# A change to a kernel

A Trainium2 kernel in Tile. Each change is traced through the code before it is run; then its result is given, and at the end why.

## The inputs

From the reference program:

~~~python
D_MODEL = 1024
BATCH = 1
SEQ = 512
DEPTH = 1
CHUNK = 64
GMLP_GROUPS = 8
GMLP_GROUP_DIM = 64
GMLP_WIDTH = GMLP_GROUPS * GMLP_GROUP_DIM
GMLP_BLOCK = 128
DIFF_HEADS = 8
DIFF_QK_DIM = 64
DIFF_V_DIM = 2 * DIFF_QK_DIM
DIFF_QK_WIDTH = DIFF_HEADS * 2 * DIFF_QK_DIM
DIFF_WIDTH = DIFF_HEADS * DIFF_V_DIM
Q_BLOCK = 128
N_GROUPS = 4
EXPERTS_PER_GROUP = 8
N_EXPERTS = N_GROUPS * EXPERTS_PER_GROUP
EXPERT_TOPK = 2
EXPERT_HIDDEN = 512
DISPATCH_BLOCK = 256
ALPHA = (2.0 * DEPTH) ** 0.25
BETA = (8.0 * DEPTH) ** -0.25
LN_EPS = 1e-5
RMS_EPS = 1e-5
OFF_U = 0
OFF_V = OFF_U + GMLP_WIDTH
OFF_Q = OFF_V + GMLP_WIDTH
OFF_K = OFF_Q + DIFF_QK_WIDTH
OFF_VAL = OFF_K + DIFF_QK_WIDTH
OFF_GA = OFF_VAL + DIFF_WIDTH
OFF_GB = OFF_GA + D_MODEL
IN_WIDTH = OFF_GB + D_MODEL
kernel_name = 'hybrid_gmlp_diffattn_hmoe_deepnorm'
~~~

The reference program's inputs, by name, type and shape:

~~~text
x: float32 [1, 512, 1024]
w_in: float32 [1, 1024, 6144]
b_in: float32 [1, 6144]
sg_ln_g: float32 [1, 512]
sg_ln_b: float32 [1, 512]
sg_w: float32 [1, 8, 128, 128]
sg_b: float32 [1, 8, 128]
w_branch_a: float32 [1, 512, 1024]
lam_q1: float32 [1, 64]
lam_k1: float32 [1, 64]
lam_q2: float32 [1, 64]
lam_k2: float32 [1, 64]
subln_g: float32 [1, 128]
w_branch_b: float32 [1, 1024, 1024]
w_out: float32 [1, 1024, 1024]
ln1_g: float32 [1, 1024]
ln1_b: float32 [1, 1024]
w_group: float32 [1, 1024, 4]
b_group: float32 [1, 4]
w_expert: float32 [1, 1024, 32]
b_expert: float32 [1, 32]
w_gate: float32 [1, 32, 1024, 512]
w_up: float32 [1, 32, 1024, 512]
w_down: float32 [1, 32, 512, 1024]
ln2_g: float32 [1, 1024]
ln2_b: float32 [1, 1024]
~~~

## The kernel

This version passes the check below. Parts that the changes do not touch are left out, as marked.

~~~python
import math
from contextlib import ExitStack
import concourse.bass as bass
import concourse.tile as tile
from concourse import mybir
from concourse.bass import ds
from concourse._compat import with_exitstack
F32 = mybir.dt.float32
F32R = mybir.dt.float32r
BF = mybir.dt.bfloat16
F16 = mybir.dt.float16
I32 = mybir.dt.int32
U32 = mybir.dt.uint32
AF = mybir.ActivationFunctionType
OP = mybir.AluOpType
AX = mybir.AxisListType.X
PS = bass.MemoryType.PSUM
T = 512
D = 1024
NT = 4
HEADS = 8
E = 32
FF = 512
CAP = 64
ALPHA = 2.0 ** 0.25
# ... lines 26 to 32 stand in the diff
def dram(ap, offset, dims):
    return bass.AP(tensor=ap.tensor, offset=ap.offset + offset, ap=dims)
@with_exitstack
def hybrid_block(ctx: ExitStack, tc: tile.TileContext, x, w_in, b_in, sg_ln_g, sg_ln_b, sg_w, sg_b,
                 w_branch_a, lam_q1, lam_k1, lam_q2, lam_k2, subln_g, w_branch_b, w_out,
                 ln1_g, ln1_b, w_group, b_group, w_expert, b_expert, w_gate, w_up, w_down,
# ... lines 39 to 41 left out
    V, S, G, P = nc.vector, nc.scalar, nc.gpsimd, nc.tensor
    psum = ctx.enter_context(tc.tile_pool(name="psum", bufs=1, space=PS))
    def bank(tag):
        return psum.tile([128, 512], F32, name="ps_" + tag, tag=tag, bufs=4)
# ... lines 46 to 48 left out
    const = ctx.enter_context(tc.tile_pool(name="const", bufs=1, side="left"))
    ident = const.tile([128, 128], F32, name="ident")
    G.memset(ident, 0.0)
    G.affine_select(out=ident, in_=ident, pattern=[[-1, 128]], compare_op=OP.not_equal, fill=1.0,
                    base=0, channel_multiplier=1)
    eps_c = const.tile([128, 1], F32, name="eps_c")
    G.memset(eps_c, EPS)
    def bcast(pool, src, off, n, name, **kw):
# ... lines 57 to 65 stand in the diff
    def slot(tag, dtype=F32, shape=(128, 4, 512)):
        pool = big
        if tag in ("Z0", "Z1", "E0"):
            pool = late
        elif tag in ("E1", "E2"):
            pool = late2
        elif tag in ("E3", "E4"):
            pool = late3
        elif tag[0] == "S":
            pool = sTp
        elif tag[0] == "F":
            pool = rx
        return pool.tile(list(shape), dtype, name="s" + tag, tag=tag)
# ... lines 79 to 86 left out
    def split(src, hi, lo):
        S.copy(hi, src)
        V.tensor_sub(lo, src, hi.bitcast(F32))
# ... lines 90 to 92 left out
    def wload(parts):
        raw = big.tile([128, 2, 512], F32, name="wraw", tag="raw", bufs=2)
        c = 0
        for src, row0, ld, col0, n in parts:
            nc.sync.dma_start(raw[:, :, c:c + n], dram(src, row0 * ld + col0, [[ld, 128], [128 * ld, 2], [1, n]]))
            c += n
        return raw
    def wsplit(raw, nsplit=3):
        w = slot(f"W{wcount[0] % nsplit}", F32R, [128, 2] + list(raw.shape[1:]))
# ... lines 102 to 105 left out
        P.matmul(o, lhsT=lh, rhs=rh, start=first, stop=False)
        P.matmul(o, lhsT=lh, rhs=rl, start=False, stop=False)
        P.matmul(o, lhsT=ll, rhs=rh, start=False, stop=last)
# ... lines 109 to 111 left out
    X = [slot(f"X{i}", F32R) for i in range(4)]
# ... lines 113 to 119 left out
    def transpose_x(d, xs):
        pt = bank("w")
# ... lines 122 to 135 left out
    G.iota(dist, pattern=[[-1, 512]], base=384, channel_multiplier=1, allow_small_or_imprecise_dtypes=True)
# ... lines 137 to 159 left out
    for i, src in enumerate((lam_q1, lam_k1, lam_q2, lam_k2)):
        G.dma_start(lq[:, i, :], dram(src, 0, [[0, 128], [1, 64]]))
    def lambda_value():
        lscr, lsum, lexp = lbuf[:, 256:320], lbuf[:, 320:322], lbuf[:, 322:324]
        for i in range(2):
            V.scalar_tensor_tensor(lscr, lq[:, 2 * i], 1.0, lq[:, 2 * i + 1], op0=OP.mult, op1=OP.mult,
                                   accum_out=lsum[:, i:i + 1])
# ... lines 167 to 173 left out
    for part in (1, 0):
# ... lines 175 to 208 left out
    def start_qk(acc, xs):
# ... lines 210 to 222 left out
        cs = [slice(c * 128, (c + 1) * 128) for c in range(4)]
        for kk in range(2):
# ... lines 225 to 237 left out
    def project_qk(u):
        acc = [bank("acc") for _ in range(4)]
        xs = {}
        for k2 in range(4):
# ... lines 242 to 253 left out
            for c in range(4):
                for kk in range(2):
                    k = 2 * k2 + kk
                    cs = slice(c * 128, (c + 1) * 128)
# ... lines 258 to 264 left out
    def take_qk(u, c, ps):
# ... lines 266 to 272 left out
        S.activation(hi, ps, AF.Identity, bias=b)
# ... lines 274 to 276 left out
        else:
            for i in range(2):
                rows = slice(64 * i, 64 * i + 64)
# ... lines 280 to 287 left out
        for dst, src in moves:
# ... lines 289 to 319 left out
    def head_steps(base, h, QS, K1, K2, vh, vl, at_once=False):
# ... lines 321 to 336 left out
        def exps(qt):
            for c in range(2):
                j = qt * 2 + c
                S.activation(ee[qt][c], ee[qt][c], AF.Exp, bias=small["nmx"][:, j:j + 1], scale=-1.0,
                             accum_out=small["sm"][:, j:j + 1])
# ... lines 342 to 351 left out
        def transposed(g):
            pt = bank("w")
# ... lines 354 to 394 left out
    def mean_squares(o32):
        pm = bank("w")
        for r in range(2):
# ... lines 398 to 400 left out
            for c in range(4):
                P.matmul(pm[32 * c:32 * c + 32, :], lhsT=strip[:, r], rhs=sq[c], start=r == 0, stop=r == 1,
                         skip_group_check=True)
        return pm
    def sublayer_norm(o32, pm):
# ... lines 406 to 410 left out
        G.iota(hw[:, 0].rearrange("p (r c) n -> p r c n", r=2), pattern=[[1, 2], [32, 4], [0, 128]], base=0,
               channel_multiplier=-1, allow_small_or_imprecise_dtypes=True)
# ... lines 413 to 496 left out
    for g in range(2):
        pt = bank("w")
# ... lines 499 to 523 left out
    for g in range(8):
        pm = bank("w")
        gs = slice(g * 64, (g + 1) * 64)
        po = pm[:, :256].rearrange("p (n c) -> p n c", n=4)
        mm3(po, wsT[g // 4][0][:, g % 4], wsT[g // 4][1][:, g % 4], vvh[:, :, gs], vvl[:, :, gs], True, True)
        V.scalar_tensor_tensor(vv[:, :, gs], po, bs[:, g:g + 1], uu[:, :, gs], op0=OP.add, op1=OP.mult)
    for f in range(4):
        pt = bank("w")
        for t in range(NT):
            P.transpose(pt[:, t * 128:(t + 1) * 128], vv[:, t, f * 128:(f + 1) * 128], ident)
        split(pt, *zT[f])
# ... lines 535 to 542 left out
    h = [hp.tile([128, D], F32, name=f"h{t}") for t in range(NT)]
    sTp = mkpool(ctx, "sTp", "left")
    S_ = [slot(f"S{i}", F32R) for i in range(4)]
    sT = [(S_[f // 2][:, 2 * (f % 2)], S_[f // 2][:, 2 * (f % 2) + 1]) for f in range(8)]
    slot("E1")
    slot("E2")
# ... lines 549 to 555 left out
    def big4(i, name, shape=(128, 2, T)):
        return (rp1 if i else rp0).tile(list(shape), F32, name=name, tag=f"t{i}")
    big4(0, "part")
    LA = rq.tile([128, NT, 40], F32, name="LA")
    M8 = rq.tile([128, NT, 2, 8], F32, name="M8")
    wb = rq.tile([128, NT, E], F32, name="wb")
    gx = rq.tile([128, NT, 8], F32, name="gx")
    gw = rq.tile([128, 3, NT], F32, name="gw")
    G.memset(LA, -BIG)
    AHEAD = 21
    ring = ["E0", "E1", "E2", "O0", "O1", "O2", "O3", "Z0", "Z1", "X0", "X1", "X2", "X3", "S0", "S1"]
    chunks, loaded = {}, set()
    def ring_at(i):
# ... lines 569 to 602 stand in the diff
            if tag == "raw":
                held[tag] = [big.tile([128, 2, 512], F32, name="craw", tag="raw", bufs=2) for _ in range(2)]
            elif tag == "F1":
                held[tag] = [slot(tag, F32, (128, 2, 512))]
            else:
                c = whole[tag] = slot(tag, F32, (128, 2, 2, 512))
                held[tag] = [c[:, kk] for kk in range(2)]
        return held[tag]
    def load_half(i, kk):
        if (i, kk) not in loaded:
            loaded.add((i, kk))
            if i not in chunks:
                chunks[i] = [None, None]
            if i == 1:
                chunks[i][kk] = halves(("F1", "raw")[kk])[kk]
            else:
# ... lines 619 to 625 stand in the diff
                loaded.update(((i, 0), (i, 1)))
# ... lines 627 to 640 stand in the diff
            front += [(w_in, k2 * 256, 6144, OFF_GB + 512, 512) for k2 in range(4)]
        front += [(w_branch_b, k2 * 256, 1024, n * 512, 512) for k2 in range(4)]
        front += [(w_branch_a, k2 * 256, 1024, n * 512, 512) for k2 in range(2)]
        front += [(w_in, k2 * 256, 6144, OFF_GA + n * 512, 512) for k2 in range(4)]
    w_out0 = len(front)
    front += [(w_out, (v % 4) * 256, 1024, (v // 4) * 512, 512) for v in range(8)]
    raws, units = {}, {}
    def front_load(i):
        if i < len(front):
            raws[i] = wload([front[i]])
            c = i - w_out0 + 10
            if 5 <= c < 15:
                load_chunks(c, c + 1)
# ... lines 654 to 665 left out
    desc = const.tile([128, 32], F32, name="desc")
    G.iota(desc, pattern=[[-1, 32]], base=32, channel_multiplier=0, allow_small_or_imprecise_dtypes=True)
    eid = const.tile([128, E], F32, name="eid")
    G.iota(eid, pattern=[[1, E]], base=0, channel_multiplier=0, allow_small_or_imprecise_dtypes=True)
    grp = const.tile([128, E], F32, name="grp")
    G.iota(grp.rearrange("p (g e) -> p g e", g=4), pattern=[[1, 4], [0, 8]], base=0, channel_multiplier=0,
           allow_small_or_imprecise_dtypes=True)
    io1 = const.tile([128, CAP], F32, name="io1")
    G.iota(io1, pattern=[[1, CAP]], base=1, channel_multiplier=0, allow_small_or_imprecise_dtypes=True)
    ones_b = const.tile([128, 128], BF, name="ones_b")
    G.memset(ones_b, 1.0)
    tri = const.tile([128, 128], BF, name="tri")
    G.affine_select(out=tri, in_=ones_b, pattern=[[1, 128]], compare_op=OP.is_gt, fill=0.0, base=0,
                    channel_multiplier=-1)
# ... lines 680 to 690 stand in the diff
    nc.sync.dma_start(wr[:, :, 0:32], dram(w_expert, 0, [[32, 128], [128 * 32, 8], [1, 32]]))
    tmp = big4(2, "tmp")[:, 0]
    gbr, ones_f, br = tmp[0:16, 0:128], tmp[:, 128:256], tmp[:, 256:292]
    G.dma_start(gbr[0:8], dram(ln1_g, 0, [[128, 8], [1, 128]]))
    G.dma_start(gbr[8:16], dram(ln1_b, 0, [[128, 8], [1, 128]]))
    G.dma_start(br[:, 32:36], dram(b_group, 0, [[0, 128], [1, 4]]))
    G.dma_start(br[:, 0:32], dram(b_expert, 0, [[0, 128], [1, 32]]))
    G.memset(ones_f, 1.0)
    rc_ = rq.tile([128, 36], F32, name="rc")
    gbx = const.tile([128, 3, 8], F32, name="gbx")
    gbc = rq.tile([128, 2, 8], F32, name="gbc")
    for i, src in ((0, ln1_g), (2, ln1_b)):
        G.dma_start(gbx[:, i], dram(src, 0, [[4, 128], [512, 2], [1, 4]]))
    def fold_router():
        pgb = bank("w")
        P.transpose(pgb[:, :16], gbr, ident[:16, :16])
        V.tensor_copy(gbc, pgb[:, 0:16].rearrange("p (a b) -> p a b", a=2))
        V.tensor_scalar(gbx[:, 1], gbx[:, 0], 1.0 / HSCALE, None, op0=OP.mult)
        V.tensor_tensor(wr[:, :, 36:72], wr[:, :, 0:36], gbc[:, 1, :, None].to_broadcast([128, 8, 36]), op=OP.mult)
        V.tensor_tensor(wr[:, :, 0:36], wr[:, :, 0:36], gbc[:, 0, :, None].to_broadcast([128, 8, 36]), op=OP.mult)
    def router_sums():
# ... lines 712 to 716 left out
        V.scalar_tensor_tensor(wc, psc[:, None, 0:36].to_broadcast([128, 8, 36]), -1.0 / D, wc, op0=OP.mult, op1=OP.add)
    def fm_product(us, rhs, tag, done=None, between={}):
        acc = [bank(tag) for _ in range(4)]
        for k2, u in enumerate(us):
            hi, lo = u if isinstance(u, tuple) else front_unit(u)
            for c in range(4):
                cs = slice(c * 128, (c + 1) * 128)
                for kk in range(2):
                    k = 2 * k2 + kk
# ... lines 726 to 732 left out
    def branches(n, between):
        part = [big4(c, f"part{c}") for c in range(2)]
        pc = [part[c // 2][:, c % 2] for c in range(4)]
        at = 11 * n
# ... lines 737 to 759 left out
    first = branches(0, {(0, 1): fold_router, (1, 1): router_sums})
# ... lines 761 to 780 left out
        for i, src in enumerate((ln1_g, ln1_b)):
# ... lines 782 to 786 left out
        for kk in range(2):
# ... lines 788 to 791 left out
        V.scalar_tensor_tensor(hn, hn, ALPHA, acc[t], op0=OP.mult, op1=OP.add)
    def stats(n, t):
        V.bn_stats(st1[t][:, n], h[t][:, n * 512:(n + 1) * 512])
    def transposes(n, t):
        pt = bank("acc")
        for i in range(4):
            P.transpose(pt[:, i * 128:(i + 1) * 128], h[t][:, n * 512 + i * 128:n * 512 + (i + 1) * 128], ident)
        if n:
            hT = rx.tile([128, 4, 128], F32, name="hT1")
        else:
            if t % 2 == 0:
                hTs[t // 2] = big4(0, "hT", (128, 2, 4, 128))
            hT = hTs[t // 2][:, t % 2]
        S.copy(hT, pt.rearrange("p (a b) -> p a b", a=4))
        return hT
    def logits_mm(n, t):
        pl = bank("acc")
        if n:
            P.matmul(pl[:, :36], lhsT=ident, rhs=LA[:, t, :36], start=True, stop=False)
# ... lines 811 to 816 left out
    def choose(t, pl, rstd):
        L, m8, o1 = LA[:, t], M8[:, t], O1[:, t]
        V.scalar_tensor_tensor(L[:, :36], pl[:, :36], rstd, rc_, op0=OP.mult, op1=OP.add)
        if "L" in dbg:
            nc.sync.dma_start(dbg["L"][t], L[:, :36])
        i8 = rq.tile([128, 2, 8], U32, name="i8", bufs=2)
        M = rq.tile([128, E], F32, name="M", bufs=2)
        V.max(out=m8[:, 0], in_=L[:, 32:40])
        V.max_index(out=i8[:, 0], in_max=m8[:, 0], in_values=L[:, 32:40])
        V.tensor_scalar(M, grp, i8[:, 0, 0:1], -BIG, op0=OP.not_equal, op1=OP.mult)
        V.tensor_add(M, M, L[:, 0:32])
        V.max(out=m8[:, 1], in_=M)
        V.max_index(out=i8[:, 1], in_max=m8[:, 1], in_values=M)
        V.tensor_scalar(o1, eid, i8[:, 1, 0:1], None, op0=OP.is_equal)
        V.scalar_tensor_tensor(sel[:, t], eid, i8[:, 1, 1:2], o1, op0=OP.is_equal, op1=OP.add)
    def rank_mm(t):
        pr = bank("acc")
        for s in range(t):
            P.matmul(pr[:, :E], lhsT=ones_b, rhs=sel[:, s], start=s == 0, stop=False)
        P.matmul(pr[:, :E], lhsT=tri, rhs=sel[:, t], start=t == 0, stop=True)
        return pr
    def rank(t, pr):
        V.scalar_tensor_tensor(RS[:, t], pr[:, :E], 1.0, sel[:, t], op0=OP.add, op1=OP.mult)
        V.tensor_tensor(oh0[:, t].rearrange("p (e s) -> p e s", e=2), io1[:, None, :].to_broadcast([128, 2, CAP]),
                        RS[:, t, 0:2, None].to_broadcast([128, 2, CAP]), op=OP.is_equal)
# ... lines 842 to 858 stand in the diff
        V.tensor_tensor(gx[:, :, 0:4], LA[:, :, 32:36], M8[:, :, 0, 0:1].to_broadcast([128, NT, 4]), op=OP.subtract)
        V.tensor_sub(gx[:, :, 4:5], M8[:, :, 1, 1:2], M8[:, :, 1, 0:1])
        S.activation(gx[:, :, 0:5], gx[:, :, 0:5], AF.Exp)
        S.activation(warm, eps_c, AF.Silu)
    def gate_weights():
        gs, w1, w2 = [gw[:, i] for i in range(3)]
        V.tensor_reduce(gs, gx[:, :, 0:4], axis=AX, op=OP.add)
        ex = gx[:, :, 4]
        V.scalar_tensor_tensor(w1, ex, 1.0, gs, op0=OP.add, op1=OP.mult)
        V.reciprocal(w1, w1)
        V.tensor_mul(w2, w1, ex)
        V.tensor_sub(wb, sel, O1)
# ... lines 871 to 883 stand in the diff
        V.bn_aggr(mvs[t], st1[t])
        rstds[t] = rq.tile([128, 1], F32, name="l1rstd", bufs=2)
        S.activation(rstds[t], mvs[t][:, 1:2], AF.Sqrt, bias=eps_c)
    def inverse1(t):
        V.reciprocal(rstds[t], rstds[t])
    def norm1(t):
        nb = rq.tile([128, 1], F32, name="l1nb", bufs=2)
        V.tensor_scalar(nb, mvs[t][:, 0:1], rstds[t], -1.0, op0=OP.mult, op1=OP.mult)
        S.activation(h[t], h[t], AF.Identity, bias=nb, scale=rstds[t])
    with tc.manual_schedule():
        S.activation(warm, eps_c, AF.Sqrt)
        load_chunks(0, 1)
# ... lines 896 to 914 left out
        load_chunks(15, 17)
        load_half(1, 1)
        load_lgb(0)
        load_chunks(17, 18)
# ... lines 919 to 921 left out
        for t in range(NT):
# ... lines 923 to 934 left out
            if t == 2:
                oh0 = rx.tile([128, NT, CAP * 2], F32, name="oh0")
# ... lines 937 to 941 left out
        load_chunks(18, 22)
        t = NT - 1
        pg = [bank("w"), bank("w")]
        hT1[t] = transposes(1, t)
        norm1(t)
        gather0_mm(pg, 0)
# ... lines 948 to 950 left out
        gather0_mm(pg, 1)
        gather0_mm(pg, 2, range(4))
        rank_of(t)
        gather0_mm(pg, 2, range(4, 8))
        gather0_mm(pg, 3)
        xe = evacuate(pg, True)
# ... lines 957 to 974 stand in the diff
        gate_weights()
    assert len(ring) + 1 == AHEAD
    p4.close()
    late3 = mkpool(ctx, "late3", "right")
    slot("E3")
    slot("E4")
    mw = mkpool(ctx, "mw", "left")
    HS = [late3.tile([128, 4, D], F16, name=f"hs{i}", tag=f"E{3 + i}") for i in range(2)]
    hs = {}
    y = h
    for tag in ("ohi", "olo"):
        mw.tile([128, 512], F32, name=tag, tag=tag)
    for i in range(2):
        mw.tile([128, NT, 2, CAP], F16, name="oh", tag="oh", bufs=2)
    def part_block(v, d):
        return v[:, d % 4 * 256 + d // 4 * 128:d % 4 * 256 + d // 4 * 128 + 128]
    def split_h(t):
# ... lines 992 to 994 left out
        S.activation(ha, hp, AF.Copy, scale=HSCALE)
        V.scalar_tensor_tensor(hb, hp, HSCALE, ha, op0=OP.mult, op1=OP.subtract)
    load_lgb(1)
    def scale_h(eng, t, n):
        cs = slice(n * 512, (n + 1) * 512)
# ... lines 1000 to 1008 stand in the diff
            for t in range(NT):
                for j in range(2):
                    P.matmul(pg[d // 4][:, (d % 4) * 128:(d % 4 + 1) * 128], lhsT=part_block(hs[t][j], d),
                             rhs=ohf[:, t], start=d % 4 == 0 and t == 0 and j == 0, stop=t == NT - 1 and j == 1,
# ... lines 1013 to 1025 stand in the diff
        V.tensor_scalar(ohT, tok1, tid, None, op0=OP.is_equal)
        return ohT
    def glu(pg, pu, scale=1.0 / WSCALE):
        sl = mw.tile([128, FF], F32, name="sl", tag="olo")
        S.activation(sl, pg, AF.Silu)
        V.scalar_tensor_tensor(sl, sl, scale, pu, op0=OP.mult, op1=OP.mult)
        return sl
    def glu_transpose(sl, tag="w", hT=None, wide=True):
        pt = bank(tag)
        for f in range(4):
            P.transpose(pt[:, f * 128:(f + 1) * 128], sl[:, f::4] if wide else sl[:, f * 128:(f + 1) * 128], ident)
        if hT is None:
            hT = mv.tile([128, 4, 128], F32, name="hT", tag="xh")
        S.copy(hT, pt.rearrange("p (a b) -> p a b", a=4))
        return hT
    def down_mm(p, n, hT, ks=range(4), po=None):
# ... lines 1042 to 1050 stand in the diff
        po = down_mm(p, n, hT)
        oh = mw.tile([128, 512], F32R, name="ohi", tag="ohi")
        ol = mw.tile([128, 512], F32R, name="olo", tag="olo")
        S.activation(oh, po, AF.Copy, scale=ws)
        V.scalar_tensor_tensor(ol, po, ws, oh.bitcast(F32), op0=OP.mult, op1=OP.subtract)
        return oh, ol
    def combine(p, n, ohT, oh, ol):
        pcs = [bank("w") for _ in range(NT)]
        for i, o in enumerate((oh, ol)):
            for t in range(NT):
                P.matmul(pcs[t], lhsT=ohT[:, t * 128:(t + 1) * 128], rhs=o, start=i == 0, stop=i == 1)
        for t in range(NT):
            yn = y[t][:, n * 512:(n + 1) * 512]
# ... lines 1064 to 1078 stand in the diff
                        V.scalar_tensor_tensor(scr, desc, ecur, wov[:, t], op0=OP.is_equal, op1=OP.mult, accum_out=wc)
                        pgu = [bank("acc"), bank("acc")]
                        for d2 in range(2):
                            hx = mw.tile([128, 4, 128], F32, name="hx", tag="ohi")
                            pt = bank("w")
                            for i in range(4):
                                d = 4 * d2 + i
                                for j in range(2):
                                    P.matmul(pt[:, i * 128:(i + 1) * 128], lhsT=part_block(hs[t][j], d),
                                             rhs=identb, start=i == 0 and j == 0, stop=j == 1, skip_group_check=True)
                            for i in range(4):
                                d = 4 * d2 + i
                                V.tensor_scalar(hx[:, i], pt[:, i * 128:(i + 1) * 128], gbx[:, 1, d:d + 1],
                                                gbx[:, 2, d:d + 1], op0=OP.mult, op1=OP.add)
                            for i in range(4):
                                k = 4 * d2 + i
                                for src, o in ((w_gate, pgu[0]), (w_up, pgu[1])):
# ... lines 1096 to 1102 stand in the diff
                        aT = glu_transpose(glu(*pgu, 1.0), hT=mv.tile([128, 4, 128], F32, name="aT", tag="ohT"),
                                           wide=False)
                        for n in range(2):
                            po = bank("acc")
                            for k in range(4):
# ... lines 1108 to 1114 stand in the diff
                            yn = y[t][:, n * 512:(n + 1) * 512]
                            V.scalar_tensor_tensor(yn, po, wc, yn, op0=OP.mult, op1=OP.add)
# ... lines 1117 to 1132 stand in the diff
    def row_parts(row, hi, lo):
        split(row, hi, lo)
        return hi, lo
    def spread(parts, pb, **kw):
        for i in range(2):
            P.matmul(pb, lhsT=ones_r, rhs=parts[i], start=i == 0, stop=i == 1 and not kw, **kw)
    pc = []
    def y_banks():
        pc.extend(bank("w") for _ in range(NT))
        return lambda t: P.matmul(pc[t], lhsT=ident, rhs=y[t][:, 512:], start=True, stop=False, skip_group_check=True)
    def pair(p, gu, ohf, nxt):
        tid, ws = slot_info(p, ohf)
# ... lines 1145 to 1163 stand in the diff
            for t in range(NT):
                scale_h(V, t, 1)
            load_chunks(11 + AHEAD, 12 + AHEAD)
        combine(p, 1, ohT, *o1)
        nx2 = one_hot(p + 2) if p + 2 < NP else None
        if p != OVERFLOW_AFTER:
            gu = gate_up(p + 1, xe, y_banks() if p == NP - 3 else None)
        return gu, nxt, nx2, xe
    def last_pairs(gu, ohf, nxt):
        G.memset(ones_r.bitcast(F32), 1.0)
# ... lines 1174 to 1180 stand in the diff
        for n in range(2):
            v = slot(spare[n], F32R)
            ov[pp[0], n], ov[pp[1], n] = (v[:, 0], v[:, 1]), (v[:, 2], v[:, 3])
        hot = slot(spare[2], F32R)
        hTs = slot(spare[3])
        parts = {}
        for j in range(4):
            places = (ov[pp[j // 2], 0][j % 2], ov[pp[j // 2], 1][j % 2]) if j < 3 else (hot[:, 2], hot[:, 3])
            parts[j] = row_parts(l2[j // 2][0:1, j % 2], *[v[0:1] for v in places])
        ohT, ws, hT = {}, {}, {}
        def expand(p, gu, ohf, filler=()):
            tid, ws[p] = slot_info(p, ohf, "acc")
            sl = glu(*gu)
            for f in filler[:1]:
                f()
            i = p - pp[0]
            hT[p] = glu_transpose(sl, "acc", hTs[:, i].rearrange("p (a b) -> p a b", a=4), wide=False)
            for f in filler[1:]:
                f()
            ohT[p] = hot[:, i]
            V.tensor_scalar(ohT[p], tok1, tid, None, op0=OP.is_equal)
        def split_out(p, n, po, cs):
            oh, ol = [v[:, cs] for v in ov[p, n]]
            S.activation(oh, po[:, cs], AF.Copy, scale=ws[p])
            V.scalar_tensor_tensor(ol, po[:, cs], ws[p], oh.bitcast(F32), op0=OP.mult, op1=OP.subtract)
        pg = []
        def gather_half(d):
            pg.append(bank("acc"))
            gather_mm(pg, nxt, d, d + 4)
        expand(pp[0], gu, ohf, (lambda: gather_half(0), lambda: gather_half(4)))
        xe = evacuate(pg)
        for j in range(3):
            pb = bank("acc")
            spread(parts[j], pb)
            S.copy(l2[j // 2][:, j % 2], pb)
        gu = gate_up(pp[1], xe)
        S.activation(warm2, eps_c, AF.Silu)
        first = down_mm(pp[0], 0, hT[pp[0]], range(1))
# ... lines 1219 to 1227 left out
        def combine1(p, cs, hs=range(2), stop=False):
# ... lines 1229 to 1232 left out
        def columns(po, m):
            p = pp[1]
            cs = slice(m * 128, (m + 1) * 128)
            for k in range(4):
                for j in range(2):
                    P.matmul(po[j * 64:(j + 1) * 64, cs], lhsT=hT[p][:, k, j * 64:(j + 1) * 64],
                             rhs=chunks[where[p, 10 + m // 2]][m % 2][:, j, k * 128:(k + 1) * 128],
                             start=k == 0 and m % 2 == 0, stop=k == 3, skip_group_check=True)
        a, b = pp
        most, rest = slice(0, 256), slice(256, 512)
        split_out(a, 0, down_mm(a, 0, hT[a], range(2, 4), first), full)
        po = down_mm(b, 0, hT[b], range(1))
        combine0(a, (0, 1))
        down_mm(b, 0, hT[b], range(1, 2), po)
        combine0(a, (2, 3))
        split_out(b, 0, down_mm(b, 0, hT[b], range(2, 4), po), full)
        po = down_mm(a, 1, hT[a], range(1))
        combine0(b, (0, 1))
        down_mm(a, 1, hT[a], range(1, 2), po)
        combine0(b, (2, 3))
        split_out(a, 1, down_mm(a, 1, hT[a], range(2, 4), po), full)
        for t in range(NT):
            V.bn_stats(st2[t][:, 0], y[t][:, 0:512])
        po = [bank("acc"), bank("acc")]
        columns(po[0], 0)
        combine1(a, full, (0, ))
        columns(po[0], 1)
        split_out(b, 1, po[0], most)
        combine1(a, full, (1, ))
        columns(po[1], 2)
        combine1(b, most)
        for t in range(NT):
            V.bn_stats(st2[t][:, 1], pc[t][:, most])
        columns(po[1], 3)
        split_out(b, 1, po[1], rest)
        return l2, parts[3], lambda: combine1(b, rest, stop=True)
# ... lines 1269 to 1276 stand in the diff
            V.bn_aggr(mv2[:, t], st2[t])
        def root(t):
            S.activation(sc[:, t, 0:1], mv2[:, t, 1:2], AF.Sqrt, bias=eps_c)
        def scaled(t):
            V.scalar_tensor_tensor(z[:, t], pc[t], mv2[:, t, 0:1], l2[0][:, 1], op0=OP.subtract, op1=OP.mult)
        def inverse(t):
            V.reciprocal(sc[:, t, 0:1], sc[:, t, 0:1])
        def offset(t):
            V.tensor_scalar(sc[:, t, 1:2], mv2[:, t, 0:1], sc[:, t, 0:1], -1.0, op0=OP.mult, op1=OP.mult)
        def diagonal(t):
            S.activation(diag[:, t], ident, AF.Copy, scale=sc[:, t, 0:1])
            P.matmul(pz[t], lhsT=diag[:, t], rhs=z[:, t], start=False, stop=True, skip_group_check=True)
        def store(t, n):
            cs = slice(n * 512, (n + 1) * 512)
            nc.sync.dma_start(out[0, t * 128:(t + 1) * 128, cs], y[t][:, cs])
        def first_pool(t):
            yn = y[t][:, 0:512]
            S.activation(yn, yn, AF.Identity, bias=sc[:, t, 1:2], scale=sc[:, t, 0:1])
            G.tensor_mul(yn, yn, l2[0][:, 0])
            G.tensor_add(yn, yn, l2[1][:, 0])
        def first_dve(t):
            yn = y[t][:, 0:512]
            V.scalar_tensor_tensor(yn, yn, mv2[:, t, 0:1], l2[0][:, 0], op0=OP.subtract, op1=OP.mult)
            V.scalar_tensor_tensor(yn, yn, sc[:, t, 0:1], l2[1][:, 0], op0=OP.mult, op1=OP.add)
        def second(t):
            S.copy(y[t][:, 512:], pz[t])
        def second_dve(t):
            V.scalar_tensor_tensor(y[t][:, 512:], z[:, t], sc[:, t, 0:1], pz[t], op0=OP.mult, op1=OP.add)
        def keep_warm(n):
            for i in range(n):
                P.matmul(pz[3], lhsT=zero_b, rhs=ones_b[:, None, :].to_broadcast([128, 4, 128]), start=False, stop=False,
                         skip_group_check=True)
# ... lines 1309 to 1317 left out
    with tc.manual_schedule():
        load_chunks(0, AHEAD + 7)
        ohf = one_hot(0)
# ... lines 1321 to 1324 left out
        G.iota(tok1, pattern=[[1, T]], base=1, channel_multiplier=0, allow_small_or_imprecise_dtypes=True)
        for p in range(OVERFLOW_AFTER + 1):
            gu, ohf, nxt, xe = pair(p, gu, ohf, nxt)
# ... lines 1328 to 1331 left out
    with tc.manual_schedule():
        gu = gate_up(OVERFLOW_AFTER + 1, xe)
        for p in range(OVERFLOW_AFTER + 1, NP - 2):
            gu, ohf, nxt, xe = pair(p, gu, ohf, nxt)
# ... lines 1336 to 1350 left out
    for i, (shape, dtype) in enumerate(_OUTS):
# ... lines 1352 to 1358 left out
~~~

## The check

Each version is built for the chip and then run in the instruction-level simulator with its race detector on. The run must end, and the outputs must be finite and agree with the reference within bounds. A version can fail by a data race, a semaphore race, a deadlock, NaN or inf, wrong values, a read of memory that it has not written, or a refusal by the build. The simulator fills memory that was never written with NaN and refuses most reads of bytes that still belong to an earlier tile. Tile gives a tile its slot at its first write; tiles of one tag take their slots in the order in which the code first writes them, while other ready work may be reordered; a deadlock over slots is found when the kernel is built. The race detector takes semaphore waits and drains, with what follows from them, as order. Queue order serves between TensorE's matmuls and transposes, except in the row-tile case below; on another engine it does not order a compute instruction's write after an earlier compute instruction's read, whatever the distance. It also counts as data races, when nothing orders them, two engines on one PSUM bank and 32-partition quadrant, reads included; two matmuls from different row tiles of one tiling mode into one bank and quadrant; and two Pool instructions in which different Q7 cores both read or both write the same 16 partitions, the cores being counted from each operand's start partition. A wait on an engine's compute instruction covers its earlier compute instructions. Most reads of SBUF or PSUM bytes last written under another tensor's name are refused, padding included.

## Change 1, to the kernel above

~~~diff
--- before.py
+++ after.py
@@ -26,7 +26,10 @@
 LAM_INIT = 0.8 - 0.6 * math.exp(-0.3 * 0)
 EPS = 1e-5
 BIG = 1e30
-OVERFLOW_AFTER = 12
+FIXED = 6
+PER = [2, 2, 2, 4, 4, 4] + [2] * 7
+PLACE = [sum(PER[:p]) for p in range(len(PER))]
+OVERFLOW_AFTER = 4
 HSCALE, WSCALE = 2.0 ** 10, 2.0 ** 14
 SCRATCH = 1024
 OFF_Q, OFF_K, OFF_VAL, OFF_GA, OFF_GB = 1024, 2048, 3072, 4096, 5120
@@ -57,9 +60,9 @@
         t = pool.tile([128, n], F32, name=name, **kw)
         G.dma_start(t, dram(src, off, [[0, 128], [1, n]]))
         return t
-    RS = const.tile([128, NT, E], F32, name="RS")
+    RW = const.tile([128, NT, 2, E], F32, name="RW")
+    RS, Wm = RW[:, :, 0], RW[:, :, 1]
     O1 = const.tile([128, NT, E], F32, name="O1")
-    Wm = const.tile([128, NT, E], F32, name="Wm")
     def mkpool(stack, name, side):
         return stack.enter_context(tc.tile_pool(name=name, bufs=1, side=side, reuse_waits="tile"))
     big = mkpool(ctx, "big", "right")
@@ -569,34 +572,54 @@
         if i < 22:
             return ring[i - 2]
         return (ring[:10] + ["raw"] + ring[10:])[(i - 22) % AHEAD]
-    NP = E // 2
-    order = [(p, c) for p in range(NP - 2) for c in range(12)]
+    NP = len(PER)
+    order = [(p, c) for p in range(NP - 2) for c in range(6 * PER[p])]
     for cs in ((0, 8), (8, 10), (10, 12)):
         order += [(p, c) for p in (NP - 2, NP - 1) for c in range(*cs)]
     where = {pc: i for i, pc in enumerate(order)}
     def wide(i):
         p, c = order[i]
-        return c < 8 or p < NP - 2
+        return p > 0 and (c < 4 * PER[p] or p < NP - 2)
+    ids = {}
+    def expert(place):
+        if place < FIXED:
+            return slice(place, place + 1)
+        if place not in ids:
+            ids[place] = nc.values_load(
+                cnti[0:1, E + 1 + place:E + 2 + place], engines=[mybir.EngineType.SP], min_val=0, max_val=E - 1,
+                skip_runtime_bounds_check_because="a sum of a one-hot column's products with 0 to 31")
+        return ds(ids[place], 1)
     def chunk_load(dst, i, kk):
         p, c = order[i]
+        n = PER[p]
         if wide(i):
-            e, part = 2 * p + c % 2, c // 2 % 2
-            src = w_down if c >= 8 else (w_gate, w_up)[c // 4]
+            e, part = expert(PLACE[p] + c % n), c // n % 2
+            src = w_down if c >= 4 * n else (w_gate, w_up)[c // (2 * n)]
             dst = dst.rearrange("p k a b -> p (k a b)" if kk is None else "p a b -> p (a b)")
             run = dst.shape[1]
-            at = e * D * FF + (2048 if c >= 8 else 512 * FF) * part + (run * kk if kk else 0)
-            nc.sync.dma_start(dst, dram(src, at, [[4096 if c >= 8 else 2048, 128], [1, run]]))
+            at = run * kk if kk else 0
+            if c >= 4 * n:
+                rows, at = slice(0, FF), at + 2048 * part
+            else:
+                rows = slice(512 * part, 512 * part + 512)
+            nc.sync.dma_start(dst, src[0][e, rows, :].rearrange("o (p i) f -> p (o i f)", i=4)[:, at:at + run])
             return
-        if p < NP - 1 or c < 10:
-            src = dram(w_down, (2 * p * FF + 256 * (c % 2) + 128 * kk) * D + 512 * ((c - 8) // 2),
-                       [[D, 128], [FF * D, 2], [1, 512]])
+        if c < 8:
+            nc.sync.dma_start(dst, dram((w_gate, w_up)[c // 4], (2 * p * D + 256 * (c % 4) + 128 * kk) * FF,
+                                        [[FF, 128], [D * FF, 2], [1, FF]]))
+        elif p == 0:
+            nc.sync.dma_start(dst, dram(w_down, (2 * p * FF + 256 * (c % 2) + 128 * kk) * D + 512 * ((c - 8) // 2),
+                                        [[D, 128], [FF * D, 2], [1, 512]]))
         else:
             for j in range(2):
-                nc.sync.dma_start(dst[:, j].rearrange("p (k c) -> p k c", k=4),
-                                  dram(w_down, (2 * p + j) * FF * D + 512 + 256 * (c - 10) + 128 * kk,
-                                       [[D, 128], [128 * D, 4], [1, 128]]))
-            return
-        nc.sync.dma_start(dst, src)
+                w = w_down[0][expert(PLACE[p] + j)]
+                if p < NP - 1 or c < 10:
+                    r, f = 256 * (c % 2) + 128 * kk, 512 * ((c - 8) // 2)
+                    nc.sync.dma_start(dst[:, j], w[:, r:r + 128, f:f + 512].rearrange("o p f -> p (o f)"))
+                else:
+                    f = 512 + 256 * (c - 10) + 128 * kk
+                    nc.sync.dma_start(dst[:, j].rearrange("p (k c) -> p k c", k=4),
+                                      w[:, :, f:f + 128].rearrange("o (k p) f -> p (o k) f", p=128))
     held, whole = {}, {}
     def halves(tag):
         if tag not in held:
@@ -619,7 +642,7 @@
                 chunks[i][kk] = halves(ring_at(i) if i else "F0")[kk]
             chunk_load(chunks[i][kk], i, kk)
     def load_chunks(i0, i1):
-        for i in range(i0, min(i1, 12 * (E // 2))):
+        for i in range(i0, min(i1, len(order))):
             tag = ring_at(i) if i else "F0"
             if i != 1 and tag != "raw" and wide(i) and i not in chunks:
                 chunks[i] = halves(tag)
@@ -627,14 +650,15 @@
                 chunk_load(whole[tag], i, None)
             for kk in range(2):
                 load_half(i, kk)
-    def chunk(p, r, j, k):
-        if r < 8:
-            return chunks[where[p, r + 2 * (k // 4) + j]][k % 4 // 2][:, k % 2]
+    def chunk(p, m, j, k):
+        n = PER[p]
+        if p == 0:
+            return chunks[where[p, 4 * m + k // 2 if m < 2 else 8 + 2 * (m - 2) + k // 2]][k % 2][:, j]
+        if m < 2:
+            return chunks[where[p, (2 * m + k // 4) * n + j]][k % 4 // 2][:, k % 2]
         if p < NP - 2:
-            return chunks[where[p, 8 + 2 * (k // 2) + j]][k % 2][:, (r - 8) // 2]
-        return chunks[where[p, r + k // 2]][k % 2][:, j]
-    def block(v, d):
-        return v[:, d // 4 * 512 + d % 4:d // 4 * 512 + 512:4]
+            return chunks[where[p, (4 + k // 2) * n + j]][k % 2][:, m - 2]
+        return chunks[where[p, 4 + 2 * m + k // 2]][k % 2][:, j]
     front = [(w_in, k2 * 256, 6144, OFF_GB, 512) for k2 in range(3, 4)]
     for n in range(2):
         if n:
@@ -680,11 +704,15 @@
     sel = const.tile([128, NT, E], BF, name="sel")
     identb = const.tile([128, 128], F16, name="identb")
     V.tensor_copy(identb, ident)
-    aux = const.tile([128, NT, E // 2, 8], F16, name="aux")
+    tno = const.tile([128, NT, 2], F16, name="tno")
     for t in range(NT):
-        G.memset(aux[:, t, :, 1], float(128 * t))
-    G.iota(aux[:, :, :, 0], pattern=[[0, NT], [0, E // 2]], base=1, channel_multiplier=1,
-           allow_small_or_imprecise_dtypes=True)
+        G.memset(tno[:, t, 1:2], float(128 * t))
+    G.iota(tno[:, :, 0], pattern=[[0, NT]], base=1, channel_multiplier=1, allow_small_or_imprecise_dtypes=True)
+    W3 = const.tile([128, NT, E, 3], F16, name="W3")
+    cap = const.tile([128, E], F32, name="cap")
+    for p, n in enumerate(PER):
+        G.memset(cap[:, PLACE[p]:PLACE[p] + n], float(128 // n))
+    cnti = const.tile([1, 2 * E + 1], I32, name="cnti")
     wr = rz.tile([128, 8, 72], F32, name="wr")
     G.memset(wr, 0.0)
     nc.sync.dma_start(wr[:, :, 32:36], dram(w_group, 0, [[4, 128], [512, 8], [1, 4]]))
@@ -842,17 +870,17 @@
     def evacuate(pg, first=False):
         shape = (128, 8, 128)
         xe = big4(0, "xe", shape) if first else mv.tile(list(shape), F32, name="xe", tag="xh")
-        for d in (2, 3, 0, 1, 4, 5, 6, 7) if first else range(8):
+        for d in (3, 4, 0, 5, 1, 6, 2, 7) if first else range(8):
             src = pg[d // 4][:, (d % 4) * 128:(d % 4 + 1) * 128]
-            g, b = gbx[:, 0 if first else 1, d:d + 1], gbx[:, 2, d:d + 1]
-            if d % 2 == 0 if first else d < 4:
+            g, b = [v[:, d:d + 1] for v in ((gbc[:, 0], gbc[:, 1]) if first else (gbx[:, 1], gbx[:, 2]))]
+            if d < 4:
                 S.activation(xe[:, d], src, AF.Identity, bias=b, scale=g)
             else:
                 V.tensor_scalar(xe[:, d], src, g, b, op0=OP.mult, op1=OP.add)
         return xe
     def gather0_mm(pg, t, ds=range(8)):
         for d in ds:
-            P.matmul(pg[d // 4][:, (d % 4) * 128:(d % 4 + 1) * 128], lhsT=block(h[t], d),
+            P.matmul(pg[d // 4][:, (d % 4) * 128:(d % 4 + 1) * 128], lhsT=h[t][:, d * 128:(d + 1) * 128],
                      rhs=oh0[:, t], start=d % 4 == 0 and t == 0, stop=t == NT - 1,
                      skip_group_check=True)
     def gate_exps():
@@ -871,13 +899,14 @@
         V.tensor_mul(wb, wb, w2[:, :, None].to_broadcast([128, NT, E]))
         V.tensor_mul(O1, O1, w1[:, :, None].to_broadcast([128, NT, E]))
         V.tensor_add(Wm, O1, wb)
-        flat = lambda v: v.rearrange("p t e -> p (t e)")
-        ax = aux.rearrange("p t q j -> p (t q) j")[:, :, 2:8].rearrange("p q (e j) -> p q e j", j=3)
-        wv, rv = [flat(v).rearrange("p (q e) -> p q e", e=2) for v in (Wm, wb)]
-        V.tensor_scalar(ax[:, :, :, 0], wv, WSCALE, None, op0=OP.mult)
-        V.scalar_tensor_tensor(rv, wv, WSCALE, ax[:, :, :, 0], op0=OP.mult, op1=OP.subtract)
-        V.tensor_copy(ax[:, :, :, 1], rv)
-        V.tensor_sub(ax[:, :, :, 2], rv, ax[:, :, :, 1])
+        weight_parts(slice(0, FIXED), wb)
+    def weight_parts(places, rest):
+        w, r = Wm[:, :, places], rest[:, :, places]
+        a, b, c = [W3[:, :, places, i] for i in range(3)]
+        V.tensor_scalar(a, w, WSCALE, None, op0=OP.mult)
+        V.scalar_tensor_tensor(r, w, WSCALE, a, op0=OP.mult, op1=OP.subtract)
+        V.tensor_copy(b, r)
+        V.tensor_sub(c, r, b)
     mvs, rstds = {}, {}
     def aggregate1(t):
         mvs[t] = rq.tile([128, 2], F32, name="l1mv", bufs=2)
@@ -957,18 +986,20 @@
         gate_exps()
     def gate_up(p, xe, filler=None):
         pg, pu = bank("acc"), bank("acc")
-        for o, base in ((pg, 0), (pu, 4)):
-            ks = range(8) if p or base else (2, 3, 0, 1, 4, 5, 6, 7)
+        n = PER[p]
+        w = 128 // n
+        for m, o in enumerate((pg, pu)):
+            ks = range(8) if p or m else (3, 4, 5, 0, 1, 6, 2, 7)
             for k in ks:
-                if filler and base and k % 2:
+                if filler and m and k % 2:
                     filler(k // 2)
-                for j in range(2):
-                    P.matmul(o[j * 64:(j + 1) * 64, :], lhsT=xe[:, k, j * 64:(j + 1) * 64],
-                             rhs=chunk(p, base, j, k), start=k == ks[0], stop=k == ks[-1],
+                for j in range(n):
+                    P.matmul(o[j * w:(j + 1) * w, :], lhsT=xe[:, k, j * w:(j + 1) * w],
+                             rhs=chunk(p, m, j, k), start=k == ks[0], stop=k == ks[-1],
                              skip_group_check=True)
         if p:
-            done = where[p, 7] + 1
-            load_chunks(done - 8 + AHEAD, done + AHEAD)
+            done = where[p, 4 * n - 1] + 1
+            load_chunks(done - 4 * n + AHEAD, done + AHEAD)
         return pg, pu
     with tc.manual_schedule():
         gu = gate_up(0, xe)
@@ -1000,9 +1031,11 @@
         eng.scalar_tensor_tensor(y[t][:, cs], h[t][:, cs], ALPHA, lgb[n][:, 0], op0=OP.mult, op1=OP.mult)
         eng.scalar_tensor_tensor(y[t][:, cs], lgb[n][:, 1], ALPHA, y[t][:, cs], op0=OP.mult, op1=OP.add)
     def one_hot(p):
-        oh = mw.tile([128, NT, 2, CAP], F16, name="oh", tag="oh", bufs=2)
-        V.tensor_tensor(oh, io1[:, None, None, :].to_broadcast([128, NT, 2, CAP]),
-                        RS[:, :, 2 * p:2 * p + 2, None].to_broadcast([128, NT, 2, CAP]), op=OP.is_equal)
+        n = PER[p]
+        shape = [128, NT, n, 128 // n]
+        oh = mw.tile(shape, F16, name="oh", tag="oh", bufs=2)
+        V.tensor_tensor(oh, io1[:, None, None, :128 // n].to_broadcast(shape),
+                        RS[:, :, PLACE[p]:PLACE[p] + n, None].to_broadcast(shape), op=OP.is_equal)
         return oh.rearrange("p t e s -> p t (e s)")
     def gather_mm(pg, ohf, d0, d1):
         for d in range(d0, d1):
@@ -1013,13 +1046,19 @@
                              skip_group_check=True)
     def slot_info(p, ohf, tag="w"):
         pi = bank(tag)
+        n = PER[p]
+        w = 128 // n
         for t in range(NT):
-            P.matmul(pi[:, :8], lhsT=ohf[:, t], rhs=aux[:, t, p], start=t == 0, stop=t == NT - 1)
+            P.matmul(pi[:, :2], lhsT=ohf[:, t], rhs=tno[:, t], start=t == 0, stop=t == NT - 1, skip_group_check=True)
+            P.matmul(pi[:, 2:2 + 3 * n], lhsT=ohf[:, t],
+                     rhs=W3[:, t, PLACE[p]:PLACE[p] + n].rearrange("p e j -> p (e j)"), start=False, stop=t == NT - 1,
+                     skip_group_check=True)
         tid = mw.tile([128, 1], F32, name="tid", bufs=2)
         ws = mw.tile([128, 1], F32, name="ws", bufs=2)
         V.tensor_reduce(tid, pi[:, 0:2], axis=AX, op=OP.add)
-        V.tensor_reduce(ws[0:64], pi[0:64, 2:5], axis=AX, op=OP.add)
-        V.tensor_reduce(ws[64:128], pi[64:128, 5:8], axis=AX, op=OP.add)
+        for j in range(n):
+            rows = slice(j * w, (j + 1) * w)
+            V.tensor_reduce(ws[rows], pi[rows, 2 + 3 * j:5 + 3 * j], axis=AX, op=OP.add)
         return tid, ws
     def token_hot(tid):
         ohT = mv.tile([128, T], F32R, name="ohT", tag="ohT")
@@ -1042,9 +1081,10 @@
         if po is None:
             po = bank("acc")
         for k in ks:
-            for j in range(2):
-                P.matmul(po[j * 64:(j + 1) * 64, :], lhsT=hT[:, k, j * 64:(j + 1) * 64],
-                         rhs=chunk(p, 8 + 2 * n, j, k), start=k == 0, stop=k == 3,
+            w = 128 // PER[p]
+            for j in range(PER[p]):
+                P.matmul(po[j * w:(j + 1) * w, :], lhsT=hT[:, k, j * w:(j + 1) * w],
+                         rhs=chunk(p, 2 + n, j, k), start=k == 0, stop=k == 3,
                          skip_group_check=True)
         return po
     def down(p, n, hT, ws):
@@ -1064,15 +1104,19 @@
             V.tensor_add(yn, yn, pcs[t])
     def overflow():
         mx = nc.values_load(cnti[0:1, E:E + 1], min_val=0, max_val=T)
-        with tc.If(mx > CAP):
+        with tc.If(mx > 0):
             wov = O1
-            V.scalar_tensor_tensor(wov, RS, float(CAP), Wm, op0=OP.is_gt, op1=OP.mult)
+            for t in range(NT):
+                V.tensor_tensor(wov[:, t], RS[:, t], cap, op=OP.is_gt)
+                V.tensor_mul(wov[:, t], wov[:, t], Wm[:, t])
             ecur = mw.tile([128, 1], F32, name="ecur")
             V.memset(ecur, float(E + 1))
             with tc.For_i(0, E, 1) as e:
                 V.tensor_scalar(ecur, ecur, -1.0, None, op0=OP.add)
                 ce = nc.values_load(cnti[0:1, ds(e, 1)], min_val=0, max_val=T)
-                with tc.If(ce > CAP):
+                with tc.If(ce > 0):
+                    x = nc.values_load(cnti[0:1, ds(e + (E + 1), 1)], engines=[mybir.EngineType.Pool], min_val=0,
+                                       max_val=E - 1)
                     for t in range(NT):
                         wc = mw.tile([128, 1], F32, name="wc")
                         scr = mw.tile([128, E], F32, name="oscr")
@@ -1096,7 +1140,7 @@
                                     for c in range(2):
                                         cs = slice(c * 256, (c + 1) * 256)
                                         w = mw.tile([128, 1, 256], F32, name="ow")
-                                        G.dma_start(w, src[0][ds(e, 1), :, cs]
+                                        G.dma_start(w, src[0][ds(x, 1), :, cs]
                                                     .rearrange("o (n p i) f -> n i p o f", n=2, i=4)[k // 4][k % 4])
                                         P.matmul(o[:, cs], lhsT=hx[:, i], rhs=w[:, 0],
                                                  start=k == 0 and c == 0, stop=k == 7, skip_group_check=True)
@@ -1108,7 +1152,7 @@
                                 for c in range(2):
                                     cs = slice(n * 512 + c * 256, n * 512 + (c + 1) * 256)
                                     w = mw.tile([128, 1, 256], F32, name="ow")
-                                    G.dma_start(w, w_down[0][ds(e, 1), k * 128:(k + 1) * 128, cs]
+                                    G.dma_start(w, w_down[0][ds(x, 1), k * 128:(k + 1) * 128, cs]
                                                       .rearrange("o p f -> p o f"))
                                     P.matmul(po[:, c * 256:(c + 1) * 256], lhsT=aT[:, k], rhs=w[:, 0],
                                              start=k == 0 and c == 0, stop=k == 3, skip_group_check=True)
@@ -1117,16 +1161,54 @@
     st2 = [mw.tile([128, 3, 6], F32, name=f"st2{t}") for t in range(NT)]
     ones_r = mw.tile([1, 128], F32R, name="ones_r")
     zero_b = mw.tile([128, 128], BF, name="zero_b")
-    cnti = const.tile([1, E + 1], I32, name="cnti")
-    def counts():
+    perm = mw.tile([64, 2, E], F32, name="perm")
+    keys = mw.tile([64, E], F32, name="keys")
+    col = mw.tile([64, 4], F32, name="col")
+    def sort_experts():
+        G.memset(perm, 0.0)
+        G.iota(col[0:32, 0:1], pattern=[[0, 1]], base=0, channel_multiplier=1, allow_small_or_imprecise_dtypes=True)
         pn = bank("w")
         for t in range(NT):
-            P.matmul(pn[:32, :E], lhsT=ones_b[:, :32], rhs=sel[:, t], start=t == 0, stop=t == NT - 1)
-        V.tensor_copy(cnti[:, :E], pn[0:1, :E])
-        V.tensor_reduce(cnti[:, E:E + 1], pn[0:1, :E], axis=AX, op=OP.max)
+            P.matmul(pn[:64, :E], lhsT=ones_b[:, :64], rhs=sel[:, t], start=t == 0, stop=t == NT - 1)
+        pt = bank("w")
+        for t in range(NT):
+            P.transpose(pt[0:64, t * 128:(t + 1) * 128], RW[:, t].rearrange("p a e -> p (a e)"), ident)
+        rwT = mw.tile([128, 512], F32, name="rwT", tag="ohi")
+        S.copy(rwT[0:64], pt[0:64])
+        scr = mw.tile([128, E], F32, name="oscr")
+        V.scalar_tensor_tensor(keys, pn[:64, :E], 32.0, eid[0:64], op0=OP.mult, op1=OP.add)
+        V.tensor_scalar(keys[:, 0:FIXED], eid[0:64, 0:FIXED], -64.0, None, op0=OP.add)
+        for i in (0, 32):
+            v = slice(i, i + 32)
+            V.scalar_tensor_tensor(scr[v], keys[v], 1.0, ident[v, v], op0=OP.mult, op1=OP.mult,
+                                   accum_out=col[v, 2:3])
+        V.scalar_tensor_tensor(scr[0:32], pn[0:32, :E], 1.0, ident[0:32, 0:32], op0=OP.mult, op1=OP.mult,
+                               accum_out=col[0:32, 1:2])
+        V.scalar_tensor_tensor(scr[0:64], keys, col[:, 2:3], ones_b[0:64, 0:E], op0=OP.is_lt, op1=OP.mult,
+                               accum_out=col[:, 3:4])
+        for i in range(2):
+            v = slice(32 * i, 32 * i + 32)
+            V.tensor_scalar(perm[v, i], eid[v], col[v, 3:4], None, op0=OP.is_equal)
+        return rwT
+    def order_experts(rwT):
+        pq = bank("w")
+        for t in range(NT):
+            P.matmul(pq[:, 64 * t:64 * t + 64], lhsT=rwT[0:64, t * 128:(t + 1) * 128],
+                     rhs=perm.rearrange("p a e -> p (a e)"), start=t == 0, stop=True, skip_group_check=True)
+        for i in range(2):
+            P.matmul(pq[0:1, 256 + E * i:256 + E * i + E], lhsT=col[0:32, i:i + 1], rhs=perm[0:32, 0], start=False,
+                     stop=True, skip_group_check=True)
+        V.tensor_copy(cnti[:, E + 1:], pq[0:1, 256:256 + E])
+        over = mw.tile([128, E], F32, name="over", tag="oscr")
+        V.tensor_tensor(over[0:1], pq[0:1, 256 + E:256 + 2 * E], cap[0:1], op=OP.is_gt)
+        V.tensor_copy(cnti[:, :E], over[0:1])
+        V.tensor_reduce(cnti[:, E:E + 1], over[0:1], axis=AX, op=OP.max)
+        V.tensor_copy(RW.rearrange("p t a e -> p (t a) e")[:, :, FIXED:],
+                      pq[:, 0:256].rearrange("p (q e) -> p q e", e=E)[:, :, FIXED:])
+        weight_parts(slice(FIXED, E), O1)
     warm2 = mw.tile([128, 1], F32, name="warm2")
     def ln2_params():
-        l2 = halves(ring_at(12 * NP))
+        l2 = halves(ring_at(len(order)))
         for i, src in enumerate((ln2_g, ln2_b)):
             G.dma_start(l2[i][0:1], dram(src, 0, [[0, 1], [512, 2], [1, 512]]))
         return l2
@@ -1145,19 +1227,21 @@
         sl = glu(*gu)
         pg = [bank("acc"), bank("acc")]
         gather_mm(pg, nxt, 0, 2)
-        hT = glu_transpose(sl)
+        hT = glu_transpose(sl, wide=p > 0)
         ohT = token_hot(tid)
-        if p == 1:
-            counts()
+        if p == 0:
+            rwT = sort_experts()
         if p == 0:
             for t in range(NT):
                 scale_h(V, t, 0)
         gather_mm(pg, nxt, 2, 4)
         o0 = down(p, 0, hT, ws)
+        if p == 0:
+            order_experts(rwT)
         gather_mm(pg, nxt, 4, 6)
         combine(p, 0, ohT, *o0)
         o1 = down(p, 1, hT, ws)
-        load_chunks(12 * p + 7 + AHEAD, 12 * (p + 1) + AHEAD - (p == 0))
+        load_chunks(where[p, 4 * PER[p] - 1] + AHEAD, where[p + 1, 0] + AHEAD - (p == 0))
         gather_mm(pg, nxt, 6, 8)
         xe = evacuate(pg)
         if p == 0:
@@ -1174,7 +1258,7 @@
         G.memset(zero_b, 0.0)
         pp = (NP - 2, NP - 1)
         l2 = ln2_params()
-        spare = [ring_at(12 * NP + i) for i in range(1, 5)]
+        spare = [ring_at(len(order) + i) for i in range(1, 5)]
         for tag in spare:
             held.pop(tag, None)
         ov = {}
@@ -1269,8 +1353,8 @@
     def finish(l2, shift, combine_rest):
         mv2 = mw.tile([128, NT, 2], F32, name="mv2")
         sc = mw.tile([128, NT, 2], F32, name="sc")
-        z = slot(ring_at(12 * NP + 5))
-        diag = slot(ring_at(12 * NP + 6), F32, (128, 16, 128))
+        z = slot(ring_at(len(order) + 5))
+        diag = slot(ring_at(len(order) + 6), F32, (128, 16, 128))
         pz = [bank("acc") for _ in range(NT)]
         def last_stats(t):
             V.bn_stats(st2[t][:, 2], pc[t][:, 256:])
~~~

### Trace

1. Hunks in order:
- Constants: 13 groups in `PER`, `PLACE`, `OVERFLOW_AFTER = 4`.
- `RS` and `Wm` become views of `RW`.
- `order`, `wide`, `expert` and `chunk_load` are rewritten. SP registers are read from `cnti`.
- `chunk` is reindexed and `block` removed.
- `aux` is replaced by `tno`, `W3` and `cap`; `cnti` moves up and grows to 65 words.
- First evacuation uses `gbc` and contiguous blocks; `weight_parts` is new.
- `gate_up`, `one_hot`, `slot_info` and `down_mm` take 2 or 4 experts.
- Overflow uses places and loads the expert number on Pool.
- `sort_experts` and `order_experts` replace `counts`; `rwT` takes tag "ohi", `over` takes "oscr".
- `pair`, `last_pairs` and `finish` take new chunk bounds.

2. Counts. `PER` sums to 6+12+14 = 32. `PLACE` is 0,2,4,6,10,14,18,...,30. `len(order)` is 6·32 = 192, equal to the old 12·16, so `ring_at(len(order))` names the same tags. NP is 13, and the last two groups have two experts each.

3. Is group 0 laid out consistently? It is now not wide. Chunk c<8 loads rows 256·(c%4)+128·kk, and `chunk(0, m, j, k)` reads index 4m+k//2, half k%2, expert j. For m=1, k=5 that is c=6, kk=1: rows 640 to 767 of w_up, block 5. `gather0_mm` now takes `h[t][:, d*128:(d+1)*128]`, `gbc` holds the gains for feature 128d+p, and `glu_transpose(sl, wide=p > 0)` uses contiguous blocks. `gbc` was filled in `fold_router`. All four agree.

4. Wide groups of four: group 3 starts at index 36. c=0..7 is gate, 8..15 up, 16..23 down. For m=1, k=6, j=2 the index is (2+1)·4+2 = 14: 14//8 = 1 gives w_up, 14//4%2 = 1 gives rows 512 on, and half 1, entry 0 is i=2. Down, k=3: index 20+j, part 1, at=2048, half 1 is i=3. These match. Last groups: `where[p, 4 + 2*m + k//2]` gives 8 to 11, which fits the non-wide loads and `columns`.

5. Does a ring load overwrite an unread chunk, or come late? `load_chunks(0, 28)` puts 22..27 over 2..7, which `gate_up(0)` has read. In pair 0, 28..31 follow both downs and 32 follows. `gate_up(1)` loads 33..40. `gate_up(3)` loads 57..72, replacing 36..51, just used. Before it 36..56 are present, and 16 are needed. The bounds hold.

6. Is `cnti` written before SP reads it? The first place ≥6 belongs to chunk 36, loaded in `gate_up(1)` at the end of pair 0. `order_experts` writes `cnti[:, E + 1:]` earlier in pair 0, after `down(p, 0, ...)`. The highest index is 33+31 = 64, inside 65. Tile orders the cross-engine read.

7. The sort. `keys` is 32·count+e, with the first six e−64. Each key is exact. The two diagonal products fill `col[0:64, 2]`; the is_lt sum gives rank. Fixed experts rank 0..5, and ascending counts put the lightest twelve in places 6..17, exactly the four-expert groups. `perm` is zeroed, then its two diagonal blocks are written from same-quadrant operands. Of `col`, columns 0 and 1 are read on rows 0..31 only, and both are written there.

8. Does `pq` lose partial data? t=0 starts and clears the bank on all quadrants. The later columns 64,128,192 and 256..319 have clear bits and overwrite, as the Trainium skill's PSUM page states. K=64 and K=32 products both start at row 0, so they are not different row tiles of one mode. `slot_info` uses the same scheme: start at columns 0:2, then columns 2 on overwrite at t=0 and add afterwards.

9. Four-expert matmuls write 32 partitions at 0,32,64,96, each its own quadrant, each with its own start. The `ws` reductions use the same starts, and columns 2+3j to 4+3j stay within 14. W3 places 0..5 are filled by `gate_weights`; the rest before group 3's `slot_info`. `RW` columns below 6 stay untouched while groups 1 and 2 use them.

10. `rwT` shares the one-buffer tag "ohi". It is written in `sort_experts`, read in `order_experts(rwT)`, but between them `down(p, 0, hT, ws)` writes a new "ohi". Does this form a cycle? The ScalarE write of `oh` waits for the `order_experts` matmuls. Those need `rwT` (an earlier ScalarE copy), `perm` and `col` (GpSimd and VectorE work before `ol`), and a "w" bank. Banks taken are pi, pt, pn, pt; the fifth, `pq`, reuses pi, which VectorE has already reduced. On TensorE they follow `down_mm`, whose "acc" bank is freed by `glu`. None needs `oh`. The engine queues thus have no cycle; `oh` is merely delayed. Whether `manual_schedule` fixes one total order over all engines, in which case the slot could not be granted, is not printed.

11. Overflow. `wov` is by place after `RW` is rewritten, `desc` selects place e, and `x` gives the expert for the weight DMAs on Pool. `cap` is 64 or 32 by place. `O1` was scratch in `weight_parts` and is completely rewritten. `ce > 0` matches the 0/1 flags.

12. Legality and space: `cnti` writes start at partition 0, and GpSimd touches only SBUF. Dynamic slices merge a size-one dimension. `W3`+`tno`+`cap` is 912 bytes against `aux` at 1024; `mw` grows by a few hundred bytes, with a total that cannot be formed.

13. Numerics, indices and ring order close. The riskiest access is the `oh` write over `rwT`'s slot; the independence of the `order_experts` matmuls from `oh` closes it, unless the build demands one global order, which would give a slot deadlock. The forecast is a pass, with that reservation.

Verdict before the run: it passes the check (chance of passing: 60 in 100).

### Result

The version passed the check. It also gave the right result on a Trainium2 chip.

## Why change 1 passed

A near version read memory that it had not written, or went out of bounds:

~~~text
RuntimeError: Attempt to read data for psum tensor ps_w_4494 (id: 237) accessed memory that's potentially conflicting with
  - ps_w_4390 (line 48, id: 230)
~~~

From that version to this one:

~~~diff
--- before.py
+++ after.py
@@ -1193,10 +1193,10 @@
     def order_experts(rwT):
         pq = bank("w")
-        for i in range(2):
-            P.matmul(pq[0:1, 256 + E * i:256 + E * i + E], lhsT=col[0:32, i:i + 1], rhs=perm[0:32, 0], start=i == 0,
-                     stop=True, skip_group_check=True)
         for t in range(NT):
             P.matmul(pq[:, 64 * t:64 * t + 64], lhsT=rwT[0:64, t * 128:(t + 1) * 128],
-                     rhs=perm.rearrange("p a e -> p (a e)"), start=False, stop=True, skip_group_check=True)
+                     rhs=perm.rearrange("p a e -> p (a e)"), start=t == 0, stop=True, skip_group_check=True)
+        for i in range(2):
+            P.matmul(pq[0:1, 256 + E * i:256 + E * i + E], lhsT=col[0:32, i:i + 1], rhs=perm[0:32, 0], start=False,
+                     stop=True, skip_group_check=True)
         V.tensor_copy(cnti[:, E + 1:], pq[0:1, 256:256 + E])
         over = mw.tile([128, E], F32, name="over", tag="oscr")
~~~

The weak point is `pq` in `order_experts`, one bank whose products span different partitions. The first is now the t=0 product into `pq[:, 64 * t:64 * t + 64]`, with `start=t == 0`. It writes 128 partitions, so it clears the written-bits of all four quadrants over the whole bank. The later products, t=1 to 3 and the two single-row ones at columns 256 to 319, carry `start=False`, use disjoint columns and so overwrite.

The near version started with `pq[0:1, ...]`, `start=i == 0`. By the Trainium skill's PSUM page, a start clears the bank only on the quadrants that the matmul writes: here partitions 0 to 31. The four full-height products had `start=False`. On partitions 32 to 127 the t=0 product therefore met bits left in its low columns by the bank's earlier tile and would add to its data. The message reports such a read: `ps_w_4494` against `ps_w_4390`, likely `pq` and the earlier "w" tile in its bank. By the count of "w" tiles that is likely `pi` from `slot_info`, whose low columns overlap.

The rule comes from the skill page; the message agrees with it. By that rule the near order would likely give wrong sums on a chip too; not run.

The trace in hindsight. Step 8 decided it: "t=0 starts and clears the bank on all quadrants" is exactly what the near version lacked. Step 13 ranked another place as riskiest, `oh` taking the slot of `rwT`. Its reservation, first raised in step 10, rested on unprinted behaviour of `manual_schedule`; the pass settles that no slot deadlock arises. Step 12 left the space total unformed, and the build settles that it fits. The chip run agrees with the pass.

To carry over. When several matmuls of different heights share a PSUM bank and only the first has `start`, check that this first one writes every 32-partition quadrant that the later ones use.
